# A change to a kernel

A Trainium2 kernel in raw Bass for eight cores. Each change is traced through the code before it is run; then its result is given, and at the end why.

## The inputs

From the reference program:

~~~python
D_MODEL = 2048
BATCH = 4
SEQ = 2048
DEPTH = 1
D_MIX = D_MODEL
HEAD_DIM = 64
D_ATTN = D_MIX // 2
N_Q_HEADS = D_ATTN // HEAD_DIM
N_KV_HEADS = 2
Q_PER_KV = N_Q_HEADS // N_KV_HEADS
D_KV = N_KV_HEADS * HEAD_DIM
WINDOW = 128
BLOCK = WINDOW
D_SGU = D_MIX - D_ATTN
SGU_GROUPS = 8
SGU_GROUP_DIM = D_SGU // SGU_GROUPS
CHUNK = 128
D_IN = D_ATTN + 2 * D_KV + D_ATTN + 3 * D_SGU
EPS = 1e-6
def setup_inputs(seed: int = 0) -> dict:
    key = jax.random.key(seed)
    ks = jax.random.split(key, 14)
    f32 = jnp.float32
    x = jax.random.normal(ks[0], (BATCH, SEQ, D_MODEL), f32)
    c = jax.random.normal(ks[1], (BATCH, D_MODEL), f32)
    norm_g = 1.0 + 0.05 * jax.random.normal(ks[2], (DEPTH, D_MODEL), f32)
    w_ada = 0.5 * D_MODEL ** -0.5 * jax.random.normal(ks[3], (DEPTH, D_MODEL, 3 * D_MODEL), f32)
    b_ada = 0.02 * jax.random.normal(ks[4], (DEPTH, 3 * D_MODEL), f32)
    w_in = D_MODEL ** -0.5 * jax.random.normal(ks[5], (DEPTH, D_MODEL, D_IN), f32)
    attn_sinks = 0.5 * jax.random.normal(ks[6], (DEPTH, N_Q_HEADS), f32)
    sgu_ln_g = 1.0 + 0.05 * jax.random.normal(ks[7], (DEPTH, D_SGU), f32)
    sgu_ln_b = 0.02 * jax.random.normal(ks[8], (DEPTH, D_SGU), f32)
    sgu_w = CHUNK ** -0.5 * jax.random.normal(ks[9], (DEPTH, SGU_GROUPS, CHUNK, CHUNK), f32)
    sgu_b = 1.0 + 0.1 * jax.random.normal(ks[10], (DEPTH, SGU_GROUPS, CHUNK), f32)
    w_out = D_MIX ** -0.5 * jax.random.normal(ks[11], (DEPTH, D_MIX, D_MODEL), f32)
    final_g = 1.0 + 0.05 * jax.random.normal(ks[12], (D_MODEL,), f32)
    return {"x": x, "c": c, "norm_g": norm_g, "w_ada": w_ada, "b_ada": b_ada,
            "w_in": w_in, "attn_sinks": attn_sinks, "sgu_ln_g": sgu_ln_g,
            "sgu_ln_b": sgu_ln_b, "sgu_w": sgu_w, "sgu_b": sgu_b, "w_out": w_out,
            "final_g": final_g}
~~~

## The kernel

This version passes the check below. Parts that the changes do not touch are left out, as marked.

~~~python
import numpy as np
import concourse.bass as bass
import concourse.mybir as mybir
from concourse.bass_utils import run_bass_kernel_spmd
F32 = mybir.dt.float32
BF16 = mybir.dt.bfloat16
U32 = mybir.dt.uint32
ALU = mybir.AluOpType
AF = mybir.ActivationFunctionType
AX = mybir.AxisListType
D = 2048
T = 1024
TH = T + 128
NB = 8
D_IN = 5376
EPS = 1e-6
NCORES = 8
NEG = -1e30
Q0, U0, K0, V0, V1, GA0, VS0, GS0, OUT0 = 0, 8, 16, 17, 18, 19, 27, 35, 43
NU = 32
SC0, SH0, CO0, GT0 = 0, 4, 8, 13
SHM, COM, GTM = 4, 5, 6
SHIFT_AT = {11: 4, 13: 5, 16: 6}
GATE_AT = {23: 0, 28: 1, 30: 2, 33: 3}
OUTS = [(b, h) for h in range(2) for b in range(3)] + [(b, h) for b in range(3, 8) for h in range(2)]
FIN = [max(j for j, o in enumerate(OUTS) if o[0] == b) for b in range(8)]
MIX_AT = {42: 0, 43: 1, 44: 2, 47: 3, 49: 4, 51: 5, 53: 6, 55: 7}
PARTS = [(j, g) for j in range(3) for g in (0, 2, 1, 3, 4, 5, 6, 7)] + [(3, g) for g in (2, 3, 0, 4, 5, 1, 6, 7)]
SUMS = [(j, g) for j, g in PARTS if g >= 2]
def sum_bank(s):
    return (4, 5, 7)[s % 3]
def alike(i):
    return sum((SUMS[k][0] == 0) == (SUMS[i][0] == 0) for k in range(i))
def unit(i):
    half, r = i // 16, i % 16
    return r // 4, 4 * half + r % 4
STEP_POS = [(int(20.5 + 0.7 * k), int((20.5 + 0.7 * k) % 1 * 16)) for k in range(10)]
# ... lines 38 to 40 left out
def steps(g, ends):
    return [k for k, (sg, kc) in enumerate(STEP_POS) if sg == g and (kc == 15) == ends]
def pr(g):
    return g % 2
def done(g):
    return g + 1 if g < 2 else g - 5
def build_nc():
    nc = bass.Bass("TRN2", target_bir_lowering=False)
    def din(name, shape):
        return nc.dram_tensor(name, list(shape), F32, kind="ExternalInput").ap()
    x_d = din("x", [TH, D])
    c_d = din("c", [D])
    ng_d = din("norm_g", [D])
    wada_d = din("w_ada", [D, 3 * D])
    bada_d = din("b_ada", [3 * D])
    win_d = din("w_in", [D, D_IN])
    sink_d = din("sinks", [16])
    lng_d = din("ln_g", [1024])
    lnb_d = din("ln_b", [1024])
    sw_d = din("sgu_w", [8, 128, 128])
    sb_d = din("sgu_b", [1024])
    wout_d = din("w_out", [D, D])
    fg_d = din("final_g", [D])
    mask_d = din("masks", [128, 3 * 128])
    y_d = nc.dram_tensor("y", [T, D], F32, kind="ExternalOutput").ap()
    def shaped(ap, dims):
        if len(dims) == 1:
            return ap
        names = "abcd"[:len(dims)]
        sizes = dict(zip(names, dims))
        return ap.rearrange("p (%s) -> p %s" % (" ".join(names), " ".join(names)), **sizes)
    def own(name, dims, dtype, parts=128):
        n = int(np.prod(dims))
        return shaped(nc.alloc_sbuf_tensor("sb_" + name, [parts, n], dtype)[:, :], dims)
    def arena(name, nbytes):
        return nc.alloc_sbuf_tensor(name, [128, nbytes // 4], F32)
    def part(ar, off, dims, dtype):
        n = int(np.prod(dims)) * (2 if dtype == BF16 else 4)
        base = ar[:, off // 4:(off + n) // 4]
        if dtype == BF16:
            base = base.bitcast(BF16)
        return shaped(base, dims)
# ... lines 83 to 103 left out
    gate_bc = part(gate_a, 0, [D], F32)
# ... lines 105 to 107 left out
    V = own("V", [9, 128], BF16)
    R = own("R", [8, 128], F32)
    WT = own("WT", [8, 128], BF16)
    P = own("P", [3, 4, 132], BF16)
# ... lines 112 to 114 left out
    modrow = part(mrow_a, 0, [2, 512], F32)
# ... lines 116 to 120 left out
    selmat = own("selmat", [128], F32)
# ... lines 122 to 158 left out
    pp = [nc.alloc_psum_tensor("pp%d" % i, [128, 1024], F32) for i in range(4)]
    def pair(i):
        return pp[i][:, :]
    def pair_bf(i):
        return pp[i][:, :].bitcast(BF16).rearrange("p (c t) -> p c t", t=128)
    def bank(i, a=0, b=512, p=(0, 128)):
        return pp[i // 2][p[0]:p[1], (i % 2) * 512 + a:(i % 2) * 512 + b]
    SC = pp[2][:, :].rearrange("p (h k) -> p h k", h=4)
    PT = bank(6).bitcast(BF16)[:, 0:512].rearrange("p (h q) -> p h q", h=4)
    PV = bank(7, 0, 256)
    def sl(i, n=128):
        return slice(i * n, i * n + n)
    def sem(name):
        return nc.alloc_semaphore(name)
    d_c, d_cst, d_w, d_hp, d_gb, d_fg = sem("d_c"), sem("d_cst"), sem("d_w"), sem("d_hp"), sem("d_gb"), sem("d_fg")
    d_x = [sem("d_x%d" % i) for i in range(3)]
    d_ring = [sem("d_ring%d" % i) for i in range(7)]
    d_xd = [sem("d_xd%d" % i) for i in range(3)]
    d_od = [sem("d_od%d" % i) for i in range(3)]
    pe_su, pe_xt, pe_ada, pe_mt, pe_g = sem("pe_setup"), sem("pe_xt"), sem("pe_ada"), sem("pe_modt"), sem("pe_group")
    pe_S, pe_T, pe_PV, pe_mix, pe_sel, pe_o = sem("pe_scores"), sem("pe_ptrans"), sem("pe_pv"), sem("pe_mix"), sem("pe_gatesel"), sem("pe_out")
    act_gr, act_h, dve_ng = sem("act_gaterow"), sem("act_h"), sem("dve_halomask")
    act_su, act_sq, act_ev, act_mr, act_t = sem("act_setup"), sem("act_sq"), sem("act_hT"), sem("act_modrow"), sem("act_tanh")
    act_q, act_u, act_hs, act_k, act_e, act_fs = sem("act_q"), sem("act_u"), sem("act_shift"), sem("act_k"), sem("act_exp"), sem("act_fsq")
    dve_su, dve_xn, dve_ev, dve_mod, dve_h = sem("dve_setup"), sem("dve_xn"), sem("dve_hT"), sem("dve_mod"), sem("dve_h")
    dve_q, dve_k, dve_v, dve_ga, dve_gs, dve_u = sem("dve_q"), sem("dve_k"), sem("dve_v"), sem("dve_ga"), sem("dve_gs"), sem("dve_u")
    dve_hs, dve_cb, dve_us = sem("dve_shift"), sem("dve_corr"), sem("dve_ugate")
    pe_sp, act_sp, dve_sp = sem("pe_part"), sem("act_part"), sem("dve_part")
    dve_bs, dve_ag, dve_ln, pool_gt, dve_mx = sem("dve_bnstats"), sem("dve_bnaggr"), sem("dve_ln"), sem("pool_gate"), sem("dve_mixadd")
    dve_cp, dve_max, dve_rd, act_n, dve_pt, dve_at = sem("dve_sel"), sem("dve_max"), sem("dve_rden"), sem("act_norm"), sem("dve_pt"), sem("dve_attn")
    dve_m, dve_a, dve_fr, dve_o = sem("dve_outmul"), sem("dve_resid"), sem("dve_fsum"), sem("dve_y")
    pool_su, pool_rt, pool_rs, pool_e, pool_ln = sem("pool_setup"), sem("pool_rtmp"), sem("pool_rstd"), sem("pool_eps"), sem("pool_lnrstd")
    pool_mix, pool_ml, pool_a, pool_ft, pool_fr = sem("pool_mix"), sem("pool_mixlast"), sem("pool_resid"), sem("pool_ftmp"), sem("pool_frstd")
    def wcol(dram, c0, n=512):
        return dram[:, c0:c0 + n].rearrange("(k p) n -> p k n", p=128)
    XD = ((act_sq, 9), (dve_xn, 9))
    tiles = [("sc0", 1, ()), ("q0", 0, ()), ("sc1", 3, ()), ("q1", 2, ()),
             ("sc2", 1, ((pe_ada, 1),)), ("sc3", 5, ((act_sq, 9), (pe_su, 4))), ("u0", 4, XD),
             ("u1", 3, ((pe_ada, 2),)), ("sh0", 1, ((pe_ada, 3),)), ("sh1", 5, ((pe_ada, 4),)),
             ("kv", 6, ((dve_sp, 36),)), ("sh2", 1, ((pe_ada, 5),)), ("sh3", 5, ((pe_ada, 6),)),
             ("ga0", 1, ((pe_ada, 7),)), ("ga1", 5, ((pe_ada, 8),)), ("g0", 0, ((pe_ada, 9),)),
# ... lines 200 to 203 left out
    QUARTERED = ("q0", "q1", "u0", "ga0")
# ... lines 205 to 224 left out
    def emptied(e, g):
        if g < U0:
            e.wait_ge(act_q if g == 0 else dve_q, 1)
        elif g < K0:
            e.wait_ge(*((act_u, (g - U0) // 2 + 1) if g % 2 == 0 else (dve_u, (g - U0) // 2 + 1)))
        elif g == K0:
            e.wait_ge(act_k, 2)
            e.wait_ge(dve_k, 2)
        elif g == V0:
            e.wait_ge(act_k, 4)
            e.wait_ge(dve_v, 2)
        elif g == V1:
            e.wait_ge(dve_v, 3)
        elif g < VS0:
            e.wait_ge(dve_ga, g - GA0 + 1)
        elif g < GS0:
            e.wait_ge(dve_ln, g - VS0 + 1)
        elif g < OUT0:
            e.wait_ge(dve_gs, g - GS0 + 1)
        else:
            e.wait_ge(dve_m, 2 * (g - OUT0) + 2)
    def shifted(e, c):
        if c % 3 == 2:
            e.wait_ge(act_hs, c // 3 + 1)
        else:
            e.wait_ge(dve_hs, c + 1 - (c + 1) // 3)
    with nc.Block() as block:
        @block.sync
        def _(e):
            for b in range(9):
                if b >= 3:
                    e.wait_ge(act_sq, b - 2)
                    e.wait_ge(dve_xn, b - 2)
                e.dma_start(out=xs[b % 3], in_=x_d[sl(b), :]).then_inc(d_x[b % 3], 16)
                if b == 2:
                    e.dma_start(out=br[1:2, :], in_=sb_d.unsqueeze(0)).then_inc(d_cst, 16)
                    e.wait_ge(dve_su, 1)
                    e.dma_start(out=bl[0:1, :], in_=lnb_d.unsqueeze(0)).then_inc(d_cst, 16)
                    e.dma_start(out=hp, in_=mask_d[127:128, 0:1].partition_broadcast(128)).then_inc(d_hp, 16)
                    e.dma_start(out=sinkb, in_=sink_d.partition_broadcast(128)).then_inc(d_hp, 16)
            e.wait_ge(pe_ada, CO0 + 5)
            e.dma_start(out=gate_bc, in_=bada_d[2 * D:3 * D].partition_broadcast(128)).then_inc(d_gb, 16)
            e.wait_ge(pe_g, done(OUT0 - 1))
            for b in range(NB):
                if b >= 3:
                    e.wait_ge(d_od[b % 3], 16 * (b // 3))
                if b == 2:
                    e.wait_ge(d_ring[0], tile_at["w3"][1])
                e.dma_start(out=xd[b % 3], in_=x_d[sl(b + 1), :]).then_inc(d_xd[b % 3], 16)
                if b == 2:
                    e.dma_start(out=fg_bc, in_=fg_d.partition_broadcast(128)).then_inc(d_fg, 16)
                if b >= 2:
                    e.wait_ge(dve_o, b - 1)
                    e.dma_start(out=y_d[sl(b - 2), :], in_=xd[(b - 2) % 3]).then_inc(d_od[(b - 2) % 3], 16)
# ... lines 279 to 287 left out
        def _(e):
            def load(name):
                slot, _, free = tile_at[name]
                for s, v in free:
                    e.wait_ge(s, v)
                e.dma_start(out=ring[slot], in_=src_of[name]).then_inc(d_ring[slot], 16)
            def load_quarter(name, j):
                slot, _, free = tile_at[name]
                for s, v in free:
                    e.wait_ge(s, v)
                e.dma_start(out=ring[slot][:, 4 * j:4 * j + 4],
                            in_=src_of[name][:, 4 * j:4 * j + 4]).then_inc(d_quarter[name][j], 16)
# ... lines 300 to 311 left out
            e.memset(ssq, 0.0).then_inc(pool_su, 1)
            e.memset(selmat, 0.0).then_inc(pool_su, 1)
            e.wait_ge(pool_su, 5)
            for i in range(4):
                e.memset(selmat[32 * i:32 * i + 1, :], 1.0).then_inc(pool_su, 1)
            e.wait_ge(pool_su, 9)
            e.memset(mcur, 1.0).then_inc(pool_su, 1)
# ... lines 319 to 325 left out
            e.affine_select(out=mjp, in_=mjp, pattern=[[-1, 128]], compare_op=ALU.is_gt, fill=0.0,
                            base=0, channel_multiplier=1).then_inc(pool_su, 1)
            for b in range(9):
                e.wait_ge(act_sq, b + 1)
                e.tensor_scalar(out=rtmp[:, b:b + 1], in0=ssq[:, b:b + 1], scalar1=1.0 / D, scalar2=EPS,
                                op0=ALU.mult, op1=ALU.add).then_inc(pool_rt, 1)
                e.wait_ge(pool_rt, b + 1)
                e.tensor_tensor(out=rstd[:, b:b + 1], in0=rtmp[:, b:b + 1], in1=mhalf, op=ALU.pow).then_inc(pool_rs, 1)
                if b == 4:
                    e.wait_ge(dve_su, 6)
                    e.affine_select(out=Wtmp, in_=Wtmp, pattern=[[0, 8], [1, 128]], compare_op=ALU.is_ge, fill=0.0,
                                    base=0, channel_multiplier=-1).then_inc(pool_su, 1)
            def gate(t):
                e.wait_ge(act_gr, t + 1)
                e.wait_ge(d_gb, 16)
                o = gate_bc[:, sl(t, 512)]
                e.tensor_tensor(out=o, in0=o, in1=modrow[:, t % 2], op=ALU.add).then_inc(pool_gt, 1)
            for j in range(2, 4):
                load("sc%d" % j)
                load_quarter("q0", j)
                load_quarter("q1", j)
            for j in range(4):
                load_quarter("u0", j)
            for name in ("u1", "sh0", "sh1", "kv", "sh2", "sh3"):
                load(name)
            for j in range(4):
                load_quarter("ga0", j)
            for name in ("ga1", "g0", "vs0", "vs1", "g1"):
                load(name)
            gate(0)
            load("g2")
            for b in range(NB):
                e.wait_ge(dve_ag, b + 1)
                e.tensor_scalar(out=lnst[:, b, 14:15], in0=lnst[:, b, 13:14], scalar1=1.0, scalar2=EPS,
                                op0=ALU.mult, op1=ALU.add).then_inc(pool_e, 1)
                e.wait_ge(pool_e, b + 1)
                e.tensor_tensor(out=lnst[:, b, 15:16], in0=lnst[:, b, 14:15], in1=mhalf, op=ALU.pow).then_inc(pool_ln, 1)
                if b == 1:
                    load("gs0")
                    gate(1)
                if b == 3:
                    load("g3")
                    gate(2)
                if b == 6:
                    load("gs1")
                    gate(3)
            for name in ("w0", "w1", "w2", "w3"):
                load(name)
            def mix(b):
                e.wait_ge(dve_mx, b + 1)
                m = mixb[b % 2].rearrange("p (a b) -> p a b", a=8)
                n = 7 if b == 0 else 8
                e.wait_ge(dve_us, n)
                e.tensor_tensor(out=aT[:, 8:8 + n, sl(b)], in0=m[:, 0:n], in1=aT[:, 8:8 + n, sl(b)],
                                op=ALU.mult).then_inc(pool_mix, 1)
                if b == 0:
                    e.wait_ge(dve_us, 8)
                    e.tensor_tensor(out=aT[:, 15, sl(b)], in0=m[:, 7], in1=aT[:, 15, sl(b)],
                                    op=ALU.mult).then_inc(pool_ml, 1)
            def norm(b):
                e.wait_ge(dve_fr, b + 1)
                e.tensor_scalar(out=frt[:, b:b + 1], in0=fsum[:, b:b + 1], scalar1=1.0 / D, scalar2=EPS,
                                op0=ALU.mult, op1=ALU.add).then_inc(pool_ft, 1)
                e.wait_ge(pool_ft, b + 1)
                e.tensor_tensor(out=frs[:, b:b + 1], in0=frt[:, b:b + 1], in1=mhalf, op=ALU.pow).then_inc(pool_fr, 1)
            mix(0)
            for j, (b, h) in enumerate(OUTS):
# ... lines 393 to 398 left out
                for i in range(2):
                    n, bt = 2 * j + i, 2 * h + i
                    if n < 31:
                        e.wait_ge(dve_m, n + 1)
                        e.tensor_tensor(out=xd[b % 3][:, sl(bt, 512)], in0=xd[b % 3][:, sl(bt, 512)], in1=tmp[n % 2],
                                        op=ALU.add).then_inc(pool_a, 1)
            norm(7)
        @block.scalar
        def _(e):
            def copy(out, in_, scale=1.0):
                return e.activation(out=out, in_=in_, func=AF.Copy, scale=scale)
            e.dma_start(out=c16, in_=c_d.rearrange("(k p) -> k p", p=128)).then_inc(d_c, 16)
            e.dma_start(out=b48, in_=bada_d.rearrange("(k p) -> k p", p=128)).then_inc(d_c, 16)
            e.dma_start(out=ng16, in_=ng_d.rearrange("(k p) -> k p", p=128)).then_inc(d_c, 16)
            e.dma_start(out=lg8, in_=lng_d.rearrange("(k p) -> k p", p=128)).then_inc(d_c, 16)
            e.dma_start(out=Wnat, in_=sw_d.rearrange("g t s -> t g s")).then_inc(d_w, 16)
            e.wait_ge(dve_su, 2)
            e.activation(out=tT, in_=cT, func=AF.Tanh, scale=0.5).then_inc(act_su, 1)
            e.wait_ge(pool_su, 4)
            def square(b):
                e.wait_ge(d_x[b % 3], 16 * (b // 3 + 1))
                if b >= 1:
                    e.wait_ge(act_sq, b)
                e.activation(out=sq, in_=xs[b % 3], func=AF.Square, accum_out=ssq[:, b:b + 1]).then_inc(act_sq, 1)
            def mod_row(m, rows, src):
                e.wait_ge(pe_ada, rows)
                if m >= 2:
                    e.wait_ge(*((pe_mt, m - 1) if m < GTM + 2 else (pool_gt, m - GTM - 1)))
                copy(modrow[:, m % 2], src).then_inc(act_mr, 1)
            def scale(j):
                e.wait_ge(dve_mod, 2 * j + 2)
                if j == 0:
                    e.wait_ge(dve_ev, 9)
                    e.wait_ge(act_ev, 9)
                c = 4 * j + 3
                copy(hT[:, c], hT[:, c], geff[:, c:c + 1]).then_inc(act_h, 1)
            def add_shift(c):
                e.wait_ge(dve_mod, 9)
                e.wait_ge(pe_g, done(V1))
                e.activation(out=hT[:, c], in_=hT[:, c], func=AF.Identity, bias=modT[:, c:c + 1]).then_inc(act_hs, 1)
            def first_part(g):
                for h in range(2):
                    e.wait_ge(pe_sp, 2 * SUMS.index((0, g)) + h + 1)
                    copy(acc[g - 2][:, sl(h, 512)], bank(sum_bank(2 * SUMS.index((0, g)) + h)), 0.125).then_inc(act_sp, 1)
            square(0)
            for b in range(9):
                if b < 8:
                    square(b + 1)
                e.wait_ge(pe_xt, b + 1)
                copy(hT[:, 0:8, sl(b)], pair_bf(b % 2)[:, 0:8, :]).then_inc(act_ev, 1)
                if b == 6:
                    e.wait_ge(pool_su, 16)
                    copy(WT, Wtmp, 0.5).then_inc(act_su, 1)
                if b == 7:
                    mod_row(0, SC0 + 1, bank(6))
            scale(0)
            e.wait_ge(pe_su, 4)
            copy(R.rearrange("p a b -> p (a b)"), pair(2), 0.5).then_inc(act_su, 1)
            for j in range(1, 4):
                if j == 1:
# ... lines 459 to 466 left out
            e.wait_ge(pe_g, done(0))
            copy(qT[:, 0], pair(0), 0.125).then_inc(act_q, 1)
            for g in range(U0, GA0):
                if g % 2 == 0 and g < K0:
                    e.wait_ge(pe_g, done(g))
                    copy(aT[:, g], pair(pr(g))).then_inc(act_u, 1)
                if g == K0:
                    e.wait_ge(pe_g, done(K0))
                    for half in range(2):
                        copy(kdup[64 * half:64 * half + 64, 0, 128:TH], pp[pr(K0)][0:64, :]).then_inc(act_k, 1)
                if g == V0:
                    e.wait_ge(pe_g, done(V0))
                    for half in range(2):
                        copy(kdup[64 * half:64 * half + 64, 0, 0:128], bank(2 * pr(V0), 0, 128, p=(0, 64))).then_inc(act_k, 1)
            mod_row(SHM, SH0 + 4, bank(6))
            for c in range(2, 16, 3):
                add_shift(c)
            mod_row(COM, CO0 + 5, bank(4))
            def exps(i):
                if 1 <= i <= NU:
                    e.wait_ge(dve_rd, i)
                    for k in range(4):
                        e.activation(out=P[:, (i - 1) % 3, k, 0:128], in_=P[:, (i - 1) % 3, k, 0:128], func=AF.Copy,
                                     scale=rden[:, (i - 1) % 3, k:k + 1]).then_inc(act_n, 1)
                if i >= NU:
                    return
                e.wait_ge(dve_max, i + 1)
                if i >= 3:
                    e.wait_ge(pe_T, i - 2)
                    e.wait_ge(dve_rd, i - 2)
                for k in range(4):
                    e.activation(out=P[:, i % 3, k, 0:129], in_=SC[:, k, 0:129], func=AF.Exp,
                                 bias=nmax[:, i % 3, k:k + 1], accum_out=den[:, i % 3, k:k + 1]).then_inc(act_e, 1)
            tan = 0
            for g in range(GA0, OUT0):
                for k in steps(g, False):
                    if g not in GATE_AT or STEP_POS[k][1] <= 9:
                        exps(k)
                if g in GATE_AT:
                    t = GATE_AT[g]
                    mod_row(GTM + t, GT0 + t + 1, bank(2 * (1 - pr(g))))
                    e.wait_ge(pe_sel, t + 1)
                    copy(modrow[:, t % 2], bank(2 * (1 - pr(g)) + 1), 0.5).then_inc(act_gr, 1)
                    for k in steps(g, False):
                        if STEP_POS[k][1] > 9:
                            exps(k)
                if g < VS0 or g >= GS0:
                    e.wait_ge(pe_g, done(g))
                    e.wait_ge(dve_ga, min(tan, 8))
                    if tan >= 9:
                        e.wait_ge(dve_us, tan - 8)
                    e.activation(out=tnh, in_=pair(pr(g)), func=AF.Tanh, scale=0.5).then_inc(act_t, 1)
                    tan += 1
                for k in steps(g, True):
                    exps(k)
# ... lines 522 to 535 left out
        def _(e):
            def tt(out, in0, in1, op):
                return e.tensor_tensor(out=out, in0=in0, in1=in1, op=op)
            def cp(out, in_):
                return e.tensor_copy(out=out, in_=in_)
            def ts(out, in0, s1, s2, op0, op1):
                return e.tensor_scalar(out=out, in0=in0, scalar1=s1, scalar2=s2, op0=op0, op1=op1)
            def stt(out, in0, s, in1, op0, op1):
                return e.scalar_tensor_tensor(out=out, in0=in0, scalar=s, in1=in1, op0=op0, op1=op1)
# ... lines 545 to 552 left out
            e.wait_ge(act_su, 1)
            stt(cs, tT, 1.0, cT, ALU.add, ALU.mult).then_inc(dve_su, 1)
            e.wait_ge(dve_su, 4)
            cp(cact[:, :, 4], cs).then_inc(dve_su, 1)
            def normal(b):
                e.wait_ge(pool_rs, b + 1)
                if b >= 2:
                    e.wait_ge(pe_xt, b - 1)
                ts(xn[b % 2], xs[b % 3], rstd[:, b:b + 1], None, ALU.mult, ALU.bypass).then_inc(dve_xn, 1)
# ... lines 562 to 574 left out
            e.wait_ge(d_hp, 32)
            ts(negp, hp, -1.0, -NEG, ALU.add, ALU.mult).then_inc(dve_su, 1)
            def scale(j):
                c0 = 16 + 4 * j
                e.wait_ge(pe_mt, j + 1)
                stt(modT[:, c0:c0 + 4], bank(6, c0, c0 + 4), 0.5, badaT[:, c0:c0 + 4], ALU.mult, ALU.add).then_inc(dve_mod, 1)
                e.wait_ge(dve_mod, 2 * j + 1)
                stt(geff[:, 4 * j:4 * j + 4], modT[:, c0:c0 + 4], 1.0, ngT[:, 4 * j:4 * j + 4],
                    ALU.add, ALU.mult).then_inc(dve_mod, 1)
                e.wait_ge(dve_mod, 2 * j + 2)
                e.wait_ge(act_ev, 9)
                e.wait_ge(dve_ev, 9)
                for c in range(4 * j, 4 * j + 3):
                    ts(hT[:, c], hT[:, c], geff[:, c:c + 1], None, ALU.mult, ALU.bypass).then_inc(dve_h, 1)
            def add_part(j, g):
                last = SUMS.index((j - 1, g))
                for h in range(2):
                    e.wait_ge(pe_sp, 2 * SUMS.index((j, g)) + h + 1)
                    e.wait_ge(act_sp if j == 1 else dve_sp, 2 * alike(last) + h + 1)
                    a = acc[g - 2][:, sl(h, 512)]
                    stt(qT[:, g, sl(h, 512)] if j == 3 else a, bank(sum_bank(2 * SUMS.index((j, g)) + h)), 0.125, a, ALU.mult,
                        ALU.add).then_inc(dve_sp, 1)
            scale(0)
            scale(1)
# ... lines 599 to 606 left out
            for g in range(U0, GA0):
                if g % 2 == 1 and g < K0:
                    e.wait_ge(pe_g, done(g))
                    cp(aT[:, g], pair(pr(g))).then_inc(dve_u, 1)
                if g == K0:
                    e.wait_ge(pe_g, done(K0))
                    for half in range(2):
                        cp(kdup[64 * half:64 * half + 64, 1, 128:TH], pp[pr(K0)][64:128, :]).then_inc(dve_k, 1)
                if g == V0:
                    e.wait_ge(pe_g, done(V0))
                    for half in range(2):
                        cp(kdup[64 * half:64 * half + 64, 1, 0:128], bank(2 * pr(V0), 0, 128, p=(64, 128))).then_inc(dve_k, 1)
                    ts(V[:, 0:4].rearrange("p a b -> p (a b)"), bank(2 * pr(V0) + 1), 0.5, None, ALU.mult,
                       ALU.bypass).then_inc(dve_v, 1)
                    e.wait_ge(act_k, 4)
                    ts(V[:, 8], bank(2 * pr(V0), 128, 256), 0.5, None, ALU.mult, ALU.bypass).then_inc(dve_v, 1)
                if g == V1:
                    e.wait_ge(pe_g, done(V1))
                    ts(V[:, 4:8].rearrange("p a b -> p (a b)"), bank(2 * pr(V1)), 0.5, None, ALU.mult,
                       ALU.bypass).then_inc(dve_v, 1)
            e.wait_ge(pe_mt, SHM + 1)
            stt(modT[:, 0:16].rearrange("p (j m) -> p j m", j=4), bank(6, 0, 16).rearrange("p (m j) -> p j m", j=4), 0.5,
                badaT[:, 0:16].rearrange("p (j m) -> p j m", j=4), ALU.mult, ALU.add).then_inc(dve_mod, 1)
            e.wait_ge(dve_mod, 9)
            cp(shc[:, :, 4], modT[:, 0:16]).then_inc(dve_mod, 1)
            e.wait_ge(pe_g, done(V1))
            for c in range(16):
                if c % 3 != 2:
                    ts(hT[:, c], hT[:, c], modT[:, c:c + 1], None, ALU.add, ALU.bypass).then_inc(dve_hs, 1)
            e.wait_ge(pe_mt, COM + 1)
            terms = bank(7, 32, 52).rearrange("p (m j) -> p j m", j=5)
            ts(qb.rearrange("p (j m) -> p j m", j=2), terms[:, 1:3], 0.125, None, ALU.mult, ALU.bypass).then_inc(dve_cb, 1)
# ... lines 639 to 646 left out
            for g in range(2):
                ts(kdup[:, g], kdup[:, g], kb[:, g:g + 1], None, ALU.add, ALU.bypass).then_inc(dve_cb, 1)
            for c in range(8):
                ts(qT[:, c], qT[:, c], qb[:, c:c + 1], None, ALU.add, ALU.bypass).then_inc(dve_cb, 1)
            e.wait_ge(dve_v, 3)
            stt(V, bank(6, 0, 128).unsqueeze(1).broadcast_to([128, 9, 128]), 0.5, V, ALU.mult, ALU.add).then_inc(dve_cb, 1)
            mcur_b = mcur.bitcast(U32).unsqueeze(1).broadcast_to([128, 4, 128])
            mjc_b = mjc.unsqueeze(1).broadcast_to([128, 4, 128])
            mjp_b = mjp.unsqueeze(1).broadcast_to([128, 4, 128])
            def select_max(i):
                ghp, n = unit(i)
                e.wait_ge(pe_S, i + 1)
                if n == 0:
                    ts(SC[:, :, 0:128], SC[:, :, 0:128], negp, None, ALU.add, ALU.bypass).then_inc(dve_ng, 1)
                    e.wait_ge(dve_ng, ghp + 1)
                e.copy_predicated(out=SC[:, :, 0:128], mask=mcur_b, data=SC[:, :, 128:256]).then_inc(dve_cp, 1)
                e.wait_ge(dve_cp, 2 * i + 1)
                s4 = 4 * ghp
                cp(SC[:, :, 128:129].rearrange("p (a b) o -> p a b o", a=2),
                   sinkb[:, s4:s4 + 4].rearrange("p (b a) -> p a b", a=2).unsqueeze(3)).then_inc(dve_cp, 1)
                e.wait_ge(dve_cp, 2 * i + 2)
                if i >= 3:
                    e.wait_ge(act_e, 4 * (i - 2))
                e.tensor_reduce(out=nmax[:, i % 3], in_=SC[:, :, 0:129], axis=AX.X, op=ALU.max,
                                negate=True).then_inc(dve_max, 1)
            def invert(i):
                e.wait_ge(act_e, 4 * i + 4)
                if i >= 3:
                    e.wait_ge(act_n, 4 * (i - 2))
                e.reciprocal(out=rden[:, i % 3], in_=den[:, i % 3]).then_inc(dve_rd, 1)
            def split(i):
                e.wait_ge(pe_T, i + 1)
                if i >= 2:
                    e.wait_ge(pe_PV, i - 1)
                tt(PTc[:, i % 2], PT, mjc_b, ALU.mult).then_inc(dve_pt, 1)
                tt(PTp[:, i % 2], PT, mjp_b, ALU.mult).then_inc(dve_pt, 1)
            def gated(i):
                ghp, n = unit(i)
                e.wait_ge(pe_PV, i + 1)
                e.wait_ge(dve_ga, 2 * ghp + 2)
                o = aT[:, 2 * ghp:2 * ghp + 2, sl(n)]
                tt(o, PV.rearrange("p (c q) -> p c q", c=2), o, ALU.mult).then_inc(dve_at, 1)
            def attend(s):
                if 0 <= s - 1 < NU:
                    invert(s - 1)
                if s < NU:
                    select_max(s)
                if 0 <= s - 3:
                    gated(s - 3)
                if 0 <= s - 2 < NU:
                    split(s - 2)
            def mix_add(g):
                b = MIX_AT[g]
                e.wait_ge(pe_mix, b + 1)
                if b == 1:
                    e.wait_ge(dve_us, 8)
                if b >= 2:
                    e.wait_ge(pool_mix, b - 1)
                    e.wait_ge(pool_ml, 1)
                p = 1 - pr(g)
                for c in range(8):
                    m = stt(mixb[b % 2][:, sl(c)], pp[p][:, sl(c)], lgT[:, c:c + 1], R[:, c], ALU.mult, ALU.add)
                m.then_inc(dve_mx, 1)
            tan = 0
            for g in range(GA0, OUT0):
                for k in steps(g, False):
                    if g not in MIX_AT or STEP_POS[k][1] <= 4:
# ... lines 714 to 719 left out
                if g < VS0:
                    c = g - GA0
                    tan += 1
                    e.wait_ge(act_t, tan)
                    stt(aT[:, c], tnh, 1.0, pair(pr(g)), ALU.add, ALU.mult).then_inc(dve_ga, 1)
                elif g < GS0:
                    b = g - VS0
                    e.wait_ge(pe_g, done(g))
                    for h in range(2):
                        e.bn_stats(out=lnst[:, b, 6 * h:6 * h + 6], in_=bank(2 * pr(g) + h)).then_inc(dve_bs, 1)
                    e.wait_ge(dve_bs, 2 * b + 2)
                    e.bn_aggr(out=lnst[:, b, 12:14], in_=lnst[:, b, 0:12]).then_inc(dve_ag, 1)
                    e.wait_ge(pool_ln, b + 1)
                    ts(vn[:, b], pair(pr(g)), lnst[:, b, 12:13], lnst[:, b, 15:16], ALU.subtract, ALU.mult).then_inc(dve_ln, 1)
                else:
                    c = g - GS0
                    tan += 1
                    e.wait_ge(act_t, tan)
                    stt(tnh, tnh, 1.0, pair(pr(g)), ALU.add, ALU.mult).then_inc(dve_gs, 1)
                    e.wait_ge(dve_gs, c + 1)
                    stt(aT[:, 8 + c], aT[:, 8 + c], ub[:, c:c + 1], tnh, ALU.add, ALU.mult).then_inc(dve_us, 1)
                for k in steps(g, True):
                    attend(k)
            def out_scale(j, i):
                n, bt = 2 * j + i, 2 * OUTS[j][1] + i
                e.wait_ge(pe_o, n + 1)
                e.wait_ge(pool_gt, 4)
                if n >= 2:
                    e.wait_ge(pool_a, n - 1)
                tt(tmp[n % 2], bank(2 * pr(OUT0 + j) + i), gate_bc[:, sl(bt, 512)], ALU.mult).then_inc(dve_m, 1)
            def norm_sum(b):
                e.wait_ge(act_fs, 2 * FIN[b] + 2)
                e.tensor_reduce(out=fsum[:, b:b + 1], in_=fss[:, b], axis=AX.X, op=ALU.add).then_inc(dve_fr, 1)
            for j in range(16):
                for f in range(NB):
                    if FIN[f] == j - 1:
                        norm_sum(f)
                if OUT0 + j in MIX_AT:
                    mix_add(OUT0 + j)
# ... lines 759 to 768 left out
            e.wait_ge(dve_m, 32)
            tt(xd[1][:, sl(3, 512)], xd[1][:, sl(3, 512)], tmp[1], ALU.add).then_inc(dve_a, 1)
            norm_sum(7)
            e.wait_ge(pool_fr, 8)
# ... lines 773 to 776 left out
        def _(e):
            def mm(out, lhs, rhs, start, stop):
                return e.matmul(out, lhsT=lhs, rhs=rhs, start=start, stop=stop)
            def tile(name):
                slot, count, _ = tile_at[name]
                if name not in QUARTERED:
                    e.wait_ge(d_ring[slot], count)
                return ring[slot]
# ... lines 785 to 791 left out
            e.wait_ge(dve_su, 3)
            def row(name, lhs, b, j=0, first=True, last=True):
                w = tile(name)
                for kc in range(16):
                    r = 32 * (kc % 4)
                    m = mm(bank(b, 0, 256 if name == "kv" else 512, p=(r, r + 32)), lhs[:, kc, 4 - j:36 - j], w[:, kc],
                           first and kc < 4, last and kc >= 12)
                m.then_inc(pe_ada, 1)
            def cols(m, b, col, n):
                e.wait_ge(act_mr, m + 1)
                for c in range(4):
                    i = mm(bank(b, col + n * c, col + n * c + n), modrow[:, m % 2, sl(c)], sel[:, 0:n], True, True)
                return i
            def scale_row(j):
                if j >= 1:
                    e.wait_ge(dve_mod, 2 * j - 1)
                row("sc%d" % j, cact, 6)
            def scale_cols(j):
                cols(j, 6, 16 + 4 * j, 1).then_inc(pe_mt, 1)
            for b in range(9):
                e.wait_ge(dve_xn, b + 1)
# ... lines 813 to 837 left out
            def part_of(j, g):
# ... lines 839 to 841 left out
                for h in range(2):
                    s = 2 * n + h
                    b = sum_bank(s) if g >= 2 else 2 * g + h
                    if g >= 2 and s >= 3:
                        m = (s - 3) // 2
                        e.wait_ge(dve_sp if SUMS[m][0] else act_sp, 2 * alike(m) + (s - 3) % 2 + 1)
                    for kc in range(4 * j, 4 * j + 4):
                        e.wait_ge(*((dve_h, 3 * j + kc % 4 + 1) if kc % 4 < 3 else (act_h, j + 1)))
                        m = mm(bank(b), w[:, kc, sl(g % 4)], hT[:, kc, 128 + h * 512:640 + h * 512],
                               kc == 0 or g >= 2 and kc % 4 == 0, kc == 15 or g >= 2 and kc % 4 == 3)
# ... lines 852 to 865 left out
            def scores(i):
# ... lines 867 to 873 left out
                for c in range(2):
                    for r in range(2):
                        rows = slice(64 * r, 64 * r + 64)
                        m = mm(SC[:, 2 * r + c, :], qT[rows, c0 + c, sl(n)], kdup[rows, g, n * 128:n * 128 + 256],
                               True, True)
                m.then_inc(pe_S, 1)
            def turn(i):
                e.wait_ge(act_n, 4 * i + 4)
                if i >= 1:
                    e.wait_ge(dve_pt, 2 * i)
                for k in range(4):
                    t = e.transpose(out=PT[:, k, :], in_=P[:, i % 3, k, 0:128], identity=ident)
                t.then_inc(pe_T, 1)
            def values(i):
                ghp, n = unit(i)
                g = ghp // 2
                e.wait_ge(dve_pt, 2 * i + 2)
                if i >= 1:
                    e.wait_ge(dve_at, i)
                for kb, src in ((0, PTp), (1, PTc)):
                    for r in range(2):
                        m = mm(PV[64 * r:64 * r + 64, :], V[:, n + kb, 64 * g:64 * g + 64],
                               src[:, i % 2, 2 * r:2 * r + 2].rearrange("p a b -> p (a b)"), kb == 0, kb == 1)
                m.then_inc(pe_PV, 1)
            def attend(s):
                if 0 <= s - 3:
                    values(s - 3)
                if 0 <= s - 2 < NU:
                    turn(s - 2)
                if s < NU:
                    scores(s)
            def terms():
                e.wait_ge(dve_mod, 9)
                cols(COM, 7, 32, 5)
                for g in range(2):
                    for half in range(2):
                        mm(bank(7, 56 + g, 57 + g, p=(64 * half, 64 * half + 64)),
                           modrow[:, COM % 2, 64 * g:64 * g + 64], sel[:, 0:1], True, True)
                mm(bank(6, 0, 128), selmat, modrow[:, COM % 2, 128:256], True, True).then_inc(pe_mt, 1)
            def beside(g, kc):
                if g == GA0 and kc == 4:
                    terms()
                if g in GATE_AT and kc == 9:
                    emptied(e, g - 1)
                    row("g%d" % GATE_AT[g], cact, 2 * (1 - pr(g)))
                for k in steps(g, kc == 15):
                    if kc == STEP_POS[k][1]:
                        attend(k)
                if g in GATE_AT and kc == 13:
                    t = GATE_AT[g]
                    e.wait_ge(act_mr, GTM + t + 1)
                    mm(bank(2 * (1 - pr(g)) + 1), selmat, modrow[:, t % 2], True, True).then_inc(pe_sel, 1)
                if g in MIX_AT and kc == (4 if g < OUT0 else 12):
                    b, p = MIX_AT[g], 1 - pr(g)
                    emptied(e, g - 1)
                    for c in range(8):
                        m = mm(pp[p][:, sl(c)], vn[:, b, sl(c)], WT[:, c], True, True)
                    m.then_inc(pe_mix, 1)
            def begin(g):
                emptied(e, g - 8 if g < U0 + 2 else g - 2)
                if g - 1 in GATE_AT:
                    e.wait_ge(act_gr, GATE_AT[g - 1] + 1)
                if g - 1 in MIX_AT:
                    e.wait_ge(dve_mx, MIX_AT[g - 1] + 1)
            def fm(g, name, j):
                w = tile(name)
                begin(g)
                for kc in range(16):
                    if name in QUARTERED and j == 0 and kc % 4 == 0:
                        e.wait_ge(d_quarter[name][kc // 4], 16)
                    if g == GA0:
                        shifted(e, kc)
                    for h in range(2):
                        m = mm(bank(2 * pr(g) + h), w[:, kc, sl(j)], hT[:, kc, 128 + h * 512:640 + h * 512],
                               kc == 0, kc == 15)
                    if kc < 15:
                        beside(g, kc)
                m.then_inc(pe_g, 1)
                beside(g, 15)
            def shift_row(g):
                if g in SHIFT_AT:
                    j = SHIFT_AT[g] - SH0
                    if j == 0:
                        e.wait_ge(dve_mod, 7)
                    row("sh%d" % j, cact, 6, j, j == 0, False)
# ... lines 959 to 968 left out
            def vblock(b, out):
                for kc in range(16):
                    m = mm(out, hT[:, kc, sl(b)], w[:, kc, 128:256], kc == 0, kc == 15)
                return m
# ... lines 973 to 981 left out
            m.then_inc(pe_g, 1)
            cols(SHM, 6, 0, 4).then_inc(pe_mt, 1)
            e.wait_ge(dve_mod, 10)
            e.wait_ge(dve_sp, 36)
# ... lines 986 to 1005 left out
            for j, (b, h) in enumerate(OUTS):
                g = OUT0 + j
                begin(g)
                e.wait_ge(dve_at, 13 + b if b < 4 else 25 + b)
                if j == 0:
                    for k0, k1 in ((0, 8), (8, 15), (15, 16)):
# ... lines 1012 to 1015 left out
                        for t in range(2):
# ... lines 1017 to 1021 left out
                            if k1 == 16:
                                m.then_inc(pe_o, 1)
                else:
                    for t in range(2):
                        w = tile("w%d" % (2 * h + t))
                        for kc in range(16):
# ... lines 1028 to 1030 left out
                            if t == 0 and kc < 15:
                                beside(g, kc)
                        m.then_inc(pe_o, 1)
                beside(g, 15)
    return nc
_MASKS = None
def _masks(has_prev):
    j = np.arange(128)[:, None]
    i = np.arange(128)[None, :]
    mp = (j > i).astype(np.float32)
    mc = (j <= i).astype(np.float32)
    m0 = mp * (1.0 if has_prev else 0.0)
    return np.ascontiguousarray(np.stack([m0, mp, mc], axis=1).reshape(128, 3 * 128))
def kernel(x, c, norm_g, w_ada, b_ada, w_in, attn_sinks, sgu_ln_g, sgu_ln_b, sgu_w, sgu_b, w_out, final_g):
    x = np.asarray(x, np.float32)
    B, S, _ = x.shape
# ... lines 1047 to 1080 left out
~~~

## The check

Each version is built for the chip and then run in the instruction-level simulator with its race detector on. The run must end, and the outputs must be finite and agree with the reference within bounds. A version can fail by a data race, a semaphore race, a deadlock, NaN or inf, wrong values, a read of memory that it has not written, or a refusal by the build. The simulator fills memory that was never written with NaN and refuses most reads of bytes that still belong to an earlier tile.

## Change 1, to the kernel above

~~~diff
--- before.py
+++ after.py
@@ -62,6 +62,7 @@
     wout_d = din("w_out", [D, D])
     fg_d = din("final_g", [D])
     mask_d = din("masks", [128, 3 * 128])
+    gsum_d = nc.dram_tensor("gsum", [4, D], F32, kind="Internal").ap()
     y_d = nc.dram_tensor("y", [T, D], F32, kind="ExternalOutput").ap()
     def shaped(ap, dims):
         if len(dims) == 1:
@@ -176,15 +177,15 @@
     d_xd = [sem("d_xd%d" % i) for i in range(3)]
     d_od = [sem("d_od%d" % i) for i in range(3)]
     pe_su, pe_xt, pe_ada, pe_mt, pe_g = sem("pe_setup"), sem("pe_xt"), sem("pe_ada"), sem("pe_modt"), sem("pe_group")
-    pe_S, pe_T, pe_PV, pe_mix, pe_sel, pe_o = sem("pe_scores"), sem("pe_ptrans"), sem("pe_pv"), sem("pe_mix"), sem("pe_gatesel"), sem("pe_out")
-    act_gr, act_h, dve_ng = sem("act_gaterow"), sem("act_h"), sem("dve_halomask")
+    pe_S, pe_T, pe_PV, pe_mix, pe_o = sem("pe_scores"), sem("pe_ptrans"), sem("pe_pv"), sem("pe_mix"), sem("pe_out")
+    act_h, dve_ng, d_gr, d_gs = sem("act_h"), sem("dve_halomask"), sem("d_gaterow"), sem("d_gatesum")
     act_su, act_sq, act_ev, act_mr, act_t = sem("act_setup"), sem("act_sq"), sem("act_hT"), sem("act_modrow"), sem("act_tanh")
     act_q, act_u, act_hs, act_k, act_e, act_fs = sem("act_q"), sem("act_u"), sem("act_shift"), sem("act_k"), sem("act_exp"), sem("act_fsq")
     dve_su, dve_xn, dve_ev, dve_mod, dve_h = sem("dve_setup"), sem("dve_xn"), sem("dve_hT"), sem("dve_mod"), sem("dve_h")
     dve_q, dve_k, dve_v, dve_ga, dve_gs, dve_u = sem("dve_q"), sem("dve_k"), sem("dve_v"), sem("dve_ga"), sem("dve_gs"), sem("dve_u")
     dve_hs, dve_cb, dve_us = sem("dve_shift"), sem("dve_corr"), sem("dve_ugate")
     pe_sp, act_sp, dve_sp = sem("pe_part"), sem("act_part"), sem("dve_part")
-    dve_bs, dve_ag, dve_ln, pool_gt, dve_mx = sem("dve_bnstats"), sem("dve_bnaggr"), sem("dve_ln"), sem("pool_gate"), sem("dve_mixadd")
+    dve_bs, dve_ag, dve_ln, dve_mx = sem("dve_bnstats"), sem("dve_bnaggr"), sem("dve_ln"), sem("dve_mixadd")
     dve_cp, dve_max, dve_rd, act_n, dve_pt, dve_at = sem("dve_sel"), sem("dve_max"), sem("dve_rden"), sem("act_norm"), sem("dve_pt"), sem("dve_attn")
     dve_m, dve_a, dve_fr, dve_o = sem("dve_outmul"), sem("dve_resid"), sem("dve_fsum"), sem("dve_y")
     pool_su, pool_rt, pool_rs, pool_e, pool_ln = sem("pool_setup"), sem("pool_rtmp"), sem("pool_rstd"), sem("pool_eps"), sem("pool_lnrstd")
@@ -262,8 +263,11 @@
                     e.dma_start(out=bl[0:1, :], in_=lnb_d.unsqueeze(0)).then_inc(d_cst, 16)
                     e.dma_start(out=hp, in_=mask_d[127:128, 0:1].partition_broadcast(128)).then_inc(d_hp, 16)
                     e.dma_start(out=sinkb, in_=sink_d.partition_broadcast(128)).then_inc(d_hp, 16)
-            e.wait_ge(pe_ada, CO0 + 5)
-            e.dma_start(out=gate_bc, in_=bada_d[2 * D:3 * D].partition_broadcast(128)).then_inc(d_gb, 16)
+            for t in range(4):
+                e.wait_ge(act_mr, GTM + t + 1)
+                e.dma_start(out=gsum_d[:, sl(t, 512)], in_=modrow[0:128:32, t % 2]).then_inc(d_gr, 16)
+            e.wait_ge(d_gs, 64)
+            e.dma_start(out=gate_bc, in_=gsum_d[0].partition_broadcast(128)).then_inc(d_gb, 16)
             e.wait_ge(pe_g, done(OUT0 - 1))
             for b in range(NB):
                 if b >= 3:
@@ -335,11 +339,13 @@
                     e.wait_ge(dve_su, 6)
                     e.affine_select(out=Wtmp, in_=Wtmp, pattern=[[0, 8], [1, 128]], compare_op=ALU.is_ge, fill=0.0,
                                     base=0, channel_multiplier=-1).then_inc(pool_su, 1)
-            def gate(t):
-                e.wait_ge(act_gr, t + 1)
-                e.wait_ge(d_gb, 16)
-                o = gate_bc[:, sl(t, 512)]
-                e.tensor_tensor(out=o, in0=o, in1=modrow[:, t % 2], op=ALU.add).then_inc(pool_gt, 1)
+            def gate_sum(i):
+                if i == 0:
+                    e.wait_ge(d_gr, 64)
+                else:
+                    e.wait_ge(d_gs, 16 * i)
+                e.dma_start(out=gsum_d[0:1], in_=bada_d[2 * D:3 * D].unsqueeze(0) if i == 0 else gsum_d[i:i + 1],
+                            accum_op=ALU.add).then_inc(d_gs, 16)
             for j in range(2, 4):
                 load("sc%d" % j)
                 load_quarter("q0", j)
@@ -352,7 +358,6 @@
                 load_quarter("ga0", j)
             for name in ("ga1", "g0", "vs0", "vs1", "g1"):
                 load(name)
-            gate(0)
             load("g2")
             for b in range(NB):
                 e.wait_ge(dve_ag, b + 1)
@@ -362,13 +367,15 @@
                 e.tensor_tensor(out=lnst[:, b, 15:16], in0=lnst[:, b, 14:15], in1=mhalf, op=ALU.pow).then_inc(pool_ln, 1)
                 if b == 1:
                     load("gs0")
-                    gate(1)
                 if b == 3:
                     load("g3")
-                    gate(2)
                 if b == 6:
+                    gate_sum(0)
+                if b == 7:
+                    gate_sum(1)
                     load("gs1")
-                    gate(3)
+            gate_sum(2)
+            gate_sum(3)
             for name in ("w0", "w1", "w2", "w3"):
                 load(name)
             def mix(b):
@@ -423,8 +430,8 @@
             def mod_row(m, rows, src):
                 e.wait_ge(pe_ada, rows)
                 if m >= 2:
-                    e.wait_ge(*((pe_mt, m - 1) if m < GTM + 2 else (pool_gt, m - GTM - 1)))
-                copy(modrow[:, m % 2], src).then_inc(act_mr, 1)
+                    e.wait_ge(*((pe_mt, m - 1) if m < GTM + 2 else (d_gr, 16 * (m - GTM - 1))))
+                copy(modrow[:, m % 2], src, 0.5 if m >= GTM else 1.0).then_inc(act_mr, 1)
             def scale(j):
                 e.wait_ge(dve_mod, 2 * j + 2)
                 if j == 0:
@@ -505,8 +512,6 @@
                 if g in GATE_AT:
                     t = GATE_AT[g]
                     mod_row(GTM + t, GT0 + t + 1, bank(2 * (1 - pr(g))))
-                    e.wait_ge(pe_sel, t + 1)
-                    copy(modrow[:, t % 2], bank(2 * (1 - pr(g)) + 1), 0.5).then_inc(act_gr, 1)
                     for k in steps(g, False):
                         if STEP_POS[k][1] > 9:
                             exps(k)
@@ -698,6 +703,8 @@
             def mix_add(g):
                 b = MIX_AT[g]
                 e.wait_ge(pe_mix, b + 1)
+                if b == 0:
+                    e.wait_ge(d_gr, 64)
                 if b == 1:
                     e.wait_ge(dve_us, 8)
                 if b >= 2:
@@ -743,7 +750,7 @@
             def out_scale(j, i):
                 n, bt = 2 * j + i, 2 * OUTS[j][1] + i
                 e.wait_ge(pe_o, n + 1)
-                e.wait_ge(pool_gt, 4)
+                e.wait_ge(d_gb, 16)
                 if n >= 2:
                     e.wait_ge(pool_a, n - 1)
                 tt(tmp[n % 2], bank(2 * pr(OUT0 + j) + i), gate_bc[:, sl(bt, 512)], ALU.mult).then_inc(dve_m, 1)
@@ -919,10 +926,6 @@
                 for k in steps(g, kc == 15):
                     if kc == STEP_POS[k][1]:
                         attend(k)
-                if g in GATE_AT and kc == 13:
-                    t = GATE_AT[g]
-                    e.wait_ge(act_mr, GTM + t + 1)
-                    mm(bank(2 * (1 - pr(g)) + 1), selmat, modrow[:, t % 2], True, True).then_inc(pe_sel, 1)
                 if g in MIX_AT and kc == (4 if g < OUT0 else 12):
                     b, p = MIX_AT[g], 1 - pr(g)
                     emptied(e, g - 1)
@@ -932,7 +935,7 @@
             def begin(g):
                 emptied(e, g - 8 if g < U0 + 2 else g - 2)
                 if g - 1 in GATE_AT:
-                    e.wait_ge(act_gr, GATE_AT[g - 1] + 1)
+                    e.wait_ge(act_mr, GTM + GATE_AT[g - 1] + 1)
                 if g - 1 in MIX_AT:
                     e.wait_ge(dve_mx, MIX_AT[g - 1] + 1)
             def fm(g, name, j):
~~~

### Trace

1. The hunks in order:
   - `gsum_d`, a new Internal DRAM tensor [4, 2048] F32.
   - Semaphores: `pe_sel`, `act_gr`, `pool_gt` go; `d_gr` and `d_gs` come.
   - SP: four stores `modrow[0:128:32, t % 2]` to `gsum_d[:, sl(t, 512)]`, each on `d_gr`. Then a wait `d_gs` 64, and `gate_bc` is loaded from `gsum_d[0]`.
   - Pool: `gate(t)` becomes `gate_sum(i)`, an accumulating DMA into `gsum_d[0:1]` on `d_gs`. Calls come at b == 6, b == 7 and after the loop; `gs1` moves to b == 7.
   - ACT: `mod_row` waits `(d_gr, 16 * (m - GTM - 1))` for m >= 8 and scales by 0.5 for m >= 6. The `pe_sel` wait and second copy go.
   - DVE: `mix_add` at b == 0 waits `d_gr` 64; `out_scale` waits `d_gb` 16.
   - PE: the selmat matmul at kc 13 goes; `begin` waits `act_mr`.

2. Is the arithmetic preserved? `row` writes four 32-partition strips at r = 0, 32, 64, 96, for gates with `lhs[:, kc, 4:36]`. Column 4 of `cact` holds `cs`, so the partial sums lie in rows 0, 32, 64, 96. The old matmul with `selmat` (ones at rows 32*i) added those four rows, ACT's second copy halved the sum, and Pool added `bada_d`. Now row 0 collects bias + row 32 + row 64 + row 96 on top of its own halved value. The values agree.

3. Shapes and engines. `modrow` is [128, 2, 512], so the slice is [4, 512], matching `gsum_d[:, sl(t, 512)]`. Its step is in dim 0, where a DMA takes its partitions. The accumulating DMAs are issued from Pool, the engine the Trainium skill's DMA page requires for accumulate; both sides are [1, 2048] F32. `gsum_d` is written over 4 x 512 columns and all four rows before `gate_sum(0)`, which waits `d_gr` 64. No unwritten bytes are read.

4. The accumulate chain: `gate_sum(0)` needs `d_gr` 64, the total of all four stores, so nothing else can fill that count. `gate_sum(1)`, (2), (3) wait `d_gs` 16, 32, 48, each issued only after the previous one's full count. At each wait exactly that many increments can exist. SP then waits 64 before reading. This chain is ordered.

5. Can it deadlock? `GATE_AT` gives t = 0, 1, 2, 3 at g = 23, 28, 30, 33. Pool's b == 6 follows `dve_ag` 7, that is g = VS0 + 6 = 33, where `mod_row(9)` also runs. `gate_sum(0)` needs `act_mr` 10, which needs `pe_ada` 17 and `d_gr` 32. None of these depends on Pool's later work: `g3` was loaded at b == 3 and `pool_ln` 7 is already issued. `gs1` is first needed at g = GS0 + 4 = 39, later than b = 7 (g = 34). The printed waits hold no cycle; the slot-free conditions of the last tiles are left out.

6. PSUM reuse on PE. At g = 23 the row goes to bank 2 * (1 - 1) = 0. `begin(24)` now waits `act_mr` 7, the increment of the only copy that reads that bank. At g = 33 the row again uses bank 0, and `begin(34)` waits `act_mr` 10. The removed selmat output needs no guard, so the banks stay protected.

7. `modrow` has two halves. m = 6 writes half 0 after `pe_mt` 5 (the SHM columns). m = 7 writes half 1 after `pe_mt` 6 (the COM terms). m = 8 rewrites half 0, which store 0 reads; m = 9 rewrites half 1, which store 1 reads. The guards are `d_gr` 16 for m = 8 and `d_gr` 32 for m = 9.

8. Does `d_gr >= 16` prove that store 0 is finished? Store 0 is issued after `act_mr` 7 and store 1 after `act_mr` 8. Between them SP executes only `e.wait_ge(act_mr, GTM + t + 1)`. `act_mr` 8 comes from `mod_row(7)`, which waits `pe_ada` 15 and `pe_mt` 6, neither tied to `d_gr`. So store 1 can be issued with store 0 still in flight, and this before ACT reaches the m = 8 wait, since `mod_row(7)` precedes it.

9. What can then fill the count? The DMA page of the Trainium skill says completion is not FIFO per issuing engine, and that with two DMAs in flight on one semaphore a lower-threshold wait can be met by the later one's increments. For a [4, 512] store over HWDGE, k is 4 and the sequencer writes the other 12 at once. Two stores in flight give 24 straight away, so `d_gr >= 16` can pass with neither landed. The wait can be met by different increments.

10. Does another line order the stores? A `begin` wait on `act_mr` shows only the copy. Pool and DVE test `d_gr` only at 64. For m = 9 the same holds: store 2 is issued after `act_mr` 9, from the m = 8 copy, so `d_gr` 32 can include store 2's increments while store 1 is pending. In elapsed time store 0 has about five groups to finish before store 1, so the values probably come out right, but time is not an ordering. The printed kernel keeps in-flight slots apart elsewhere: `d_x[b % 3]`, `d_xd[b % 3]` and `d_quarter[name][j]`.

11. Consequence for memory: with the wait ambiguous, `copy(modrow[:, 0])` for m = 8 is not ordered after store 0's read. That is a data race underneath, reached through the semaphore.

12. Remaining places. `gate_bc` is now written after `act_mr` 10 and `d_gs` 64, later than the old `pe_ada` 13, so any earlier user that old wait covered is still covered. `out_scale` waits `d_gb` 16, the only increment on that semaphore. `mix_add(42)` waits `d_gr` 64, so the modrow reads are over before `mixb` is written, whatever they share; the allocation lines are left out.

13. Weighing: arithmetic, accumulate chain, banks and progress all close. The open fault is `d_gr` shared by stores that may be in flight together, with intermediate waits at 16 and 32. The ambiguous wait comes before the overwrite it guards, so a semaphore race is the likely first report. The data race on `modrow` is second. A pass remains possible if the detector treats one queue's stores as completing in order.

Verdict before the run: it fails with a semaphore race (chance of passing: 23 in 100).

### Result

The version failed with a semaphore race.

~~~text
SemaphoreRace: Activation (I-747) waits for semaphore $134 d_gaterow >= 16, which can be met by SP (I-73) (incremented it to 16) and also by SP (I-75) (incremented it to 32): on hardware the wait may pass after either.
~~~

## Trying a fix

Steps 8 and 9 found it: I-747 is the `mod_row` wait for m = 8 at 16 on `d_gaterow`, which store 0 (I-73) or the concurrent store 1 (I-75) can fill. A wait in SP's loop separates the stores, covering m = 9 too.

~~~diff
--- before.py
+++ after.py
@@ -267,4 +267,5 @@
                 e.wait_ge(act_mr, GTM + t + 1)
                 e.dma_start(out=gsum_d[:, sl(t, 512)], in_=modrow[0:128:32, t % 2]).then_inc(d_gr, 16)
+                e.wait_ge(d_gr, 16 * (t + 1))
             e.wait_ge(d_gs, 64)
             e.dma_start(out=gate_bc, in_=gsum_d[0].partition_broadcast(128)).then_inc(d_gb, 16)
~~~

Each store is now issued only after the previous one's full count, so thresholds 16, 32 and 64 each name one set of increments. No printed cycle arises: a store already issued needs no engine to finish, and SP has no other work between stores. The semaphore names and totals stay. What remains is a fault hidden behind this one, in the accumulating chain or in memory whose allocation is left out. Chance of passing: 87 in 100.

The patched version passed the check.

The run confirms that SP's wait after each store closes the race at 16. The message named only that wait; that 32 was open too rests on step 10, and the passing run reports nothing there. The patched version was not run on a chip. The fault is cured with more order than the buffers need. Stores 0 and 1 read different halves of `modrow` and may no longer overlap, and the last wait, for 64, is redundant before `d_gs` 64. A semaphore for each half, as in `d_x[b % 3]`, would keep that overlap.

## Why change 1 failed

An increment that a wait did not count is safe if it is ordered after the wait, or after the increments that the wait counted. Otherwise, by the message and the Trainium skill's DMA page, DMAs in flight on one semaphore can fill a lower threshold.

Before the change `mod_row` waited on `pool_gt`, raised by Pool's adds, compute instructions of one engine.

By that page a chip is exposed too: the count may pass while store 0 still reads `modrow` half 0. Whether data is actually corrupted there was not tried.

The trace in hindsight. Steps 8 and 9 decided it, and both hold. The result settles the doubt closing step 13, whether the detector takes one queue's stores as completing in order, for the intermediate count of this wait: there it does not.

Step 11's race on `modrow` is the consequence of the same wait, not a separate fault; the patched version does not have it. Step 5 left the slot-free conditions of the last tiles unseen and step 12 the allocation lines; the patched version keeps the placement of `gs1` and passed.

To carry over. When several DMAs share one semaphore and a wait uses an intermediate count, check that a later DMA cannot be issued before that wait has passed or before the DMAs it counts have landed; otherwise add that order or give each buffer slot its own semaphore.
